# A change to a kernel

A Trainium2 kernel in raw Bass. Each change is traced through the code before it is run; then its result is given, and at the end why.

## The inputs

From the reference program:

~~~python
D_MODEL = 1024
BATCH = 1
SEQ = 256
DEPTH = 1
CTX_LEN = 256
GRID_W = 64
D_MIX = D_MODEL
RW_WIDTH = D_MIX // 2
RW_HEAD = 64
RW_HEADS = RW_WIDTH // RW_HEAD
DECAY_LORA = 64
AAA_LORA = 64
MLA_WIDTH = D_MIX - RW_WIDTH
MLA_HEADS = 8
QK_NOPE = 64
QK_ROPE = 32
QK_DIM = QK_NOPE + QK_ROPE
V_HEAD = MLA_WIDTH // MLA_HEADS
Q_LORA = 384
KV_LORA = 256
AXIS_DIM = QK_ROPE // 2
ROPE_THETA = 10000.0
Q_BLOCK = 128
NORM_EPS = 1e-6
LNX_EPS = 64e-5
ATTN_SCALE = QK_DIM ** -0.5
N_SHIFT = 3 * RW_WIDTH + 2 * DECAY_LORA + 2 * AAA_LORA
MLA_LAT = Q_LORA + KV_LORA + QK_ROPE
D_IN = N_SHIFT + RW_WIDTH + MLA_LAT + MLA_WIDTH
SPLITS = (N_SHIFT, N_SHIFT + RW_WIDTH, N_SHIFT + RW_WIDTH + MLA_LAT)
DEPTH_2 = 2
CHUNK = 64
SSM_WIDTH = D_MODEL // 4
SSM_GROUP = 16
SSM_GROUPS = SSM_WIDTH // SSM_GROUP
SSM_STATE = 64
GMLP_WIDTH = D_MODEL // 4
GMLP_HEADS = 4
GMLP_HEAD_DIM = GMLP_WIDTH // GMLP_HEADS
GMLP_WINDOW = 128
DIFF_WIDTH = D_MODEL // 2
DIFF_HEADS = 4
CONV_WIDTH = 3
def setup_inputs(seed=0):
    out = dict(first_inputs(seed))
    for name, value in second_inputs(seed + 1).items():
        if name != "x":
            out[name + "_2"] = value
    return out
def setup_inputs(seed=0):
    import zlib
    import numpy as np
    out = dict(_drawn_inputs(seed))
    spreads = {}
    factors = {'rw_w2': 8.0,
     'rw_a0': 7.277,
     'rw_kk': 5.737,
     'rw_ka': 6.059,
     'rw_lnx_g': 4.962,
     'rw_lnx_b': 8.0,
     'mla_q_norm_g': 8.0,
     'mla_kv_norm_g': 8.0,
     'mla_w_uq': 2.908,
     'ssm_a_re_2': 64.0,
     'ssm_a_im_2': 29.216,
     'ssm_log_dt_2': 29.504,
     'ssm_b_re_2': 40.856,
     'ssm_b_im_2': 43.128,
     'ssm_c_re_2': 40.608,
     'ssm_c_im_2': 41.2,
     'ssm_b_glu_2': 43.393,
     'gmlp_v_g_2': 5.746,
     'gmlp_b_s_2': 5.228,
     'q_norm_g_2': 4.509,
     'k_norm_g_2': 4.938,
     'subln_g_2': 4.937,
     'ffn_norm_g_2': 3.231,
     'conv_b_2': 3.173}
    for name, (base, spread) in spreads.items():
        noise = np.random.default_rng([zlib.crc32(name.encode()), seed]).standard_normal(out[name].shape)
        drawn = base * np.exp(spread * noise) if base else spread * noise
        out[name] = jnp.asarray(drawn.astype(out[name].dtype))
    for name, factor in factors.items():
        out[name] = (out[name] * factor).astype(out[name].dtype)
    return out
~~~

## The kernel

This version passes the check below. Parts that the changes do not touch are left out, as marked.

~~~python
from contextlib import ExitStack
from itertools import count as count_from
import math
import numpy as np
import concourse.bass as bass
from concourse import mybir
ALU = mybir.AluOpType
ACT = mybir.ActivationFunctionType
F32 = mybir.dt.float32
AX_X = mybir.AxisListType.X
MUL, ADD, SUB, MAX, POW = ALU.mult, ALU.add, ALU.subtract, ALU.max, ALU.pow
P = 128
D = 1024
SEQ = 256
KD = D // P
RW, HEAD, HEADS = 512, 64, 8
RB = RW // P
# ... lines 18 to 28 left out
FB = D_FF // P
# ... lines 30 to 33 left out
RING_1, RING_2 = 3, 4
# ... lines 35 to 42 left out
for table, rows in ((COLS_1, (("norm_g", 8), ("mu_prev", 14), ("mu_next", 14), ("w0", 8), ("a0", 8), ("kk", 4), ("ka", 4),
# ... lines 44 to 46 left out
    at = 0
# ... lines 48 to 52 left out
at = 0
# ... lines 54 to 96 left out
def weight_tiles(w):
    tiles = []
    def add(name, src, k, cols, at=0):
        s = src.rearrange("(k p) n -> p k n", p=P)
        half = (k + 1) // 2
# ... lines 102 to 111 stand in the diff
    add("ukv", w["mla_w_ukv"][0], 2, 1024)
    add("out_attention", w["w_out"][0, 512:1024, :], 4, 1024)
    add("out_recurrence", w["w_out"][0, 0:512, :], 4, 1024)
    fg = w["final_g"].rearrange("(o n) -> o n", o=1)
    tiles.append(("final_g", [((2048 + 512 * n, 2560 + 512 * n), None, fg[:, 512 * n:512 * n + 512].to_broadcast([P, 512])) for n in range(2)]))
    for l in range(DEPTH):
        for n, (a, b) in enumerate(((0, 256), (768, 1280), (1280, 1792), (256, 768), (1792, 2304))):
            add(("in2", l, n), w["w_in_2"][l, :, a:b], KD, b - a)
# ... lines 120 to 132 left out
PROJ = [[("w", 0, 0, 128, 512), ("a", 0, 128, 128, 512), ("g", 0, 256, 128, 256), ("g", 1, 384, 128, 256)],
# ... lines 134 to 138 left out
        [("gm", b, 128 * b, 128, 256) for b in range(4)]]
MU_BLOCK = {"r": 0, "k": 4, "v": 8, "w": 12, "a": 13}
SHIFTED = [(k, i) for tile in PROJ for k, i, *_ in tile if k in MU_BLOCK]
GATES = [(k, i) for tile in PROJ for k, i, *_ in tile if k in ("g", "gm")]
LATENTS = [(k, i) for tile in PROJ for k, i, *_ in tile if k in ("cq", "ckv", "kr")]
US = {key: n + 1 for n, key in enumerate(SHIFTED)}
ORDER = ((2, 3, 0, 1), (3, 2, 1, 0))
SCORES = [(0, (0, 1, 2, 3))] * 2 + [(1, (0, 1))] * 2 + [(1, (2, 3))] * 2
BLOCK = 32
# ... lines 148 to 154 stand in the diff
    tiles = weight_tiles(w)
    index = {name: n for n, (name, _) in enumerate(tiles)}
    first_2 = index[("in2", 0, 0)]
    slot_of, fills, replaces, owner, count = [], [], [], {}, {}
    for n, (name, _) in enumerate(tiles):
# ... lines 160 to 166 stand in the diff
        replaces.append(owner.get(s))
        owner[s] = n
    with ExitStack() as ctx:
        def sb(name, shape, dt=F32):
            return ctx.enter_context(nc.sbuf_tensor(name, shape, dt))
        con = sb("con", [P, N_CONST])
        ring = sb("ring", [P, RING_1 * SLOT])
        xc = sb("xc", [P, 4, D])
# ... lines 175 to 177 left out
        small = sb("small", [P, 512])
# ... lines 179 to 183 left out
        def take_work(at, *shape):
            n = int(np.prod(shape))
            assert at + n <= NW, (at, n)
            v = work[:, at:at + n]
            if len(shape) > 1:
                names = "abcd"[:len(shape)]
                v = v.rearrange(f"p ({' '.join(names)}) -> p {' '.join(names)}", **{k: m for k, m in zip(names, shape)})
            return v
        def C(name, n=P, rows=P):
            return con[0:rows, CONST[name]:CONST[name] + n]
        def col(name, n=1, i=0):
            a = COLS_1[name] + i
            return prm[:, a:a + n]
        bank = [ctx.enter_context(nc.psum_tensor(f"bank{b}", [P, 512], F32)) for b in range(8)]
        S = {n: ctx.enter_context(nc.semaphore(n)) for n in SEMAPHORES}
        bank_full = [ctx.enter_context(nc.semaphore(f"bank_full{b}")) for b in range(8)]
        bank_free = [ctx.enter_context(nc.semaphore(f"bank_free{b}")) for b in range(8)]
        slot_full = [ctx.enter_context(nc.semaphore(f"slot_full{s}")) for s in range(RING_2 + 2)]
        turns = {"short": 0, "long": 0}
        place = {}
        def turn(key, pool="short"):
            first, n = (0, 6) if pool == "short" else (6, 2)
            b, use = first + turns[pool] % n, turns[pool] // n
            turns[pool] += 1
            assert key not in place, key
            place[key] = (b, use + 1)
            return bank_free[b], use
        def bank_of(key):
            return bank[place[key][0]]
        def filling(key):
            return bank_full[place[key][0]], 1
        def when_full(key):
            return bank_full[place[key][0]], place[key][1]
        def emptying(key):
            return bank_free[place[key][0]], 1
        def when_empty(key):
            return bank_free[place[key][0]], place[key][1]
        vec_steps = count_from(1)
# ... lines 222 to 233 left out
        grw = take_work(9216, RB, SEQ)
        state = take_work(10240, 2, RB, 64)
        A0 = 10752
# ... lines 237 to 242 left out
        mod_rows = take_work(A0, 2 * D)
        kT = take_work(A0, HEADS, 512)
        gm = take_work(A0 + 4096, RB, SEQ)
        B0 = A0 + 5120
        hT = take_work(B0, KD, 512)
        junk = take_work(B0, D)
        xs = take_work(B0 + 4096, 4, D)
        sqk = take_work(B0 + 4096, RB, 512)
        rn = take_work(B0 + 6144, 512)
        ubuf = take_work(B0 + 8192, 2, 2, 258)
# ... lines 253 to 258 stand in the diff
        U0 = A0 + 11776
        vm = take_work(B0, 4, 512)
        qT = take_work(A0 + 7168, HEADS, SEQ)
        o_tok = take_work(A0 + 8192, 2, 512)
# ... lines 263 to 275 left out
        r_ch = take_work(A0 + 6144, 4, RB, P)
# ... lines 277 to 350 left out
        def shift_dest(key):
            kind, i = key
            return {"w": usw, "a": usa}[kind] if kind in "wa" else {"k": kb, "v": vb, "r": rb}[kind][:, i, :]
# ... lines 354 to 364 left out
        released = []
        @block.tensor
        def _(pe):
# ... lines 368 to 377 left out
            def weights_done(key=None, ins=None):
                if ins is not None:
                    ins.then_inc(S["weights_used"], 1)
                    partly[0] += 1
                released.append((bank_full[place[key][0]], place[key][1]) if ins is None else (S["weights_used"], partly[0]))
# ... lines 383 to 416 left out
            def modulation_rows(n):
                wt = weights(("ada", n), KD, 512)
                modulation_half(n, wt, 0)
                modulation_half(n, wt, 1)
            def modulation_columns(key, rows, n, ns):
                pe.wait_ge(*when_empty(("mod_row", n)))
                if n == ns[0]:
                    pe.wait_ge(*turn(key, "long"))
                b = bank_of(key)
                for m in range(4 * (n - ns[0]), 4 * (n - ns[0]) + 4):
# ... lines 427 to 433 stand in the diff
                b = bank_of(("hT", k))
# ... lines 435 to 451 stand in the diff
                    pe.wait_ge(*turn(("qT", j)))
                    b = bank_of(("qT", j))
                    for i in range(2):
# ... lines 455 to 483 left out
            def weigh_values(i):
                h, t = i // 2, i % 2
                pe.wait_ge(*when_empty(("pT", i)))
                if h == 0:
                    pe.wait_ge(*turn(("o", t), "long"))
# ... lines 489 to 512 left out
            def prepare(n):
# ... lines 514 to 520 left out
                def grams(kind, left, right):
                    for g in range(2):
                        pe.wait_ge(*turn((kind, n, g)))
# ... lines 524 to 577 left out
            def join_quarters(p):
# ... lines 579 to 583 left out
                for il in range(2):
                    for m in range(HEADS):
                        col = 32 * (8 * il + m)
# ... lines 587 to 599 left out
                for il in range(2):
                    for m in range(HEADS):
                        col = 32 * (8 * il + m)
# ... lines 603 to 689 left out
            def read_state(n):
# ... lines 691 to 695 left out
                for g in range(2):
# ... lines 697 to 699 left out
                    for j in range(4):
                        h = 2 * j + g
                        ins = mm(b[:, 64 * h:64 * h + 64], r_ch[lo:lo + 64, n - 4, j, :], state[lo:lo + 64, d, j, :],
# ... lines 703 to 705 left out
                    elif i == 3:
                        ins.then_inc(*filling(("y", c)))
            def project(wt, block):
                kind, i, off, rows, toks = block
# ... lines 710 to 717 stand in the diff
                if ks[0] == 0:
                    pe.wait_ge(*turn(("kr", 0)))
                b = bank_of(("kr", 0))
                for k in ks:
                    for t in range(4):
                        ins = mm(b[32 * t:32 * t + 32, 0:P], wt[:, k, 384:416], hT[:, k, P * t:P * t + P], start=(k == 0), stop=(k == KD - 1))
                if ks[-1] == KD - 1:
# ... lines 725 to 743 left out
            def spread_lengths(ks):
                pe.wait_ge(*when_empty("rn_T"))
                for k in ks:
                    pe.wait_ge(*turn(("kk_x", k)))
                    b = bank_of(("kk_x", k))
                    mm(b[:, :], C("expand", 512, 8)[:, P * k:P * k + P], rn[0:8, :], start=True, stop=True).then_inc(*filling(("kk_x", k)))
            def latent_sums(cs):
# ... lines 751 to 754 left out
                for c in cs:
                    sq, blocks, t = (sq_q, 3, c) if c < 2 else (sq_kv, 2, c - 2)
                    for k in range(blocks):
                        ins = mm(b[:, c:c + 1], sq[:, k, P * t:P * t + P], C("ones", 1), start=(k == 0), stop=(k == blocks - 1))
                if cs[-1] == 5:
                    ins.then_inc(*filling("lat_ssq"))
            for n in range(4):
                blocks = PROJ[n]
# ... lines 763 to 772 stand in the diff
                    at = 0
                    for l in range(DEPTH):
                        for j, rows in enumerate((COLS_2A["all"], COLS_2B["all"])):
                            ins = tr(b[:, at:at + rows], prow2[0:rows, 2 * l + j, :], ident[0:rows, 0:rows])
                            at += rows
                    ins.then_inc(*filling("prm2"))
            wt = weights(("in", 4), KD, 512)
            for t, block in enumerate(PROJ[4]):
# ... lines 781 to 1216 left out
        def _(act):
            A = nc.scalar
            for j, name in enumerate(("c", "c_ctx")):
                src = w[name].rearrange("a (k p) -> (a k) p", p=P) if name == "c" else w[name].rearrange("(k p) -> k p", p=P)
                act.dma_start(crow[8 * j:8 * j + 8, :], src).then_inc(S["crow"], 16)
# ... lines 1222 to 1226 left out
            for name, src in rows.items():
                n = src.shape[0] // P
                act.dma_start(prow[COLS_1[name]:COLS_1[name] + n, :], src.rearrange("(k p) -> k p", p=P)).then_inc(S["params_1"], 16)
            act.wait_ge(S["crow"], 32)
            A.activation(cth[0:16, :], crow[0:16, :], ACT.Tanh, scale=0.5).then_inc(S["c_tanh"], 1)
            def take_row(n):
                act.wait_ge(*when_full(("mod_row", n)))
                b = bank_of(("mod_row", n))
                A.activation(mod_rows[:, 512 * n:512 * n + 512], b[:, :], ACT.Copy).then_inc(*emptying(("mod_row", n)))
            act.wait_ge(S["x_in"], 32)
# ... lines 1237 to 1257 stand in the diff
            sq_done = 0
            for n, blocks in enumerate(PROJ[:6]):
                for at, (kind, i, off, rows_, toks) in enumerate(blocks if n < 5 else (blocks[0], blocks[1], blocks[3], blocks[2])):
                    if n == 4:
                        act.wait_ge(*when_full(("vtok", at)))
                        b = bank_of(("vtok", at))
                        A.activation(vtok[:, at, :], b[:, :], ACT.Copy).then_inc(*emptying(("vtok", at)))
                    key = (kind, i)
                    act.wait_ge(*when_full(key))
                    b = bank_of(key)
                    if kind in MU_BLOCK:
                        m = MU_BLOCK[kind] + i
                        if shifted >= 2:
# ... lines 1271 to 1286 stand in the diff
                    else:
                        lat, sq, g = (lat_q, sq_q, "q_g") if kind == "cq" else (lat_kv, sq_kv, "kv_g")
                        A.activation(lat[:, i, 0:toks], b[:, 0:toks], ACT.Copy, scale=col(g, 1, i))
                        A.activation(sq[:, i, 0:toks], b[:, 0:toks], ACT.Square).then_inc(*emptying(key))
                    if kind == "v":
                        act.wait_ge(S["kkf"], i + 1)
                        A.activation(sqk[:, i, :], kk[:, i, :], ACT.Square).then_inc(S["kk_sq"], 1)
            def gate_tanh(i):
                q = len(GATES) - 4 + i
                act.wait_ge(*when_full(GATES[q]))
                act.wait_ge(*when_empty(GATES[q - 2]))
                A.activation(gtmp[:, q % 2, :], bank_of(GATES[q])[:, 0:SEQ], ACT.Tanh, scale=0.5).then_inc(S["g_tanh"], 1)
# ... lines 1299 to 1313 left out
            def growths(n):
                d = n % 2
                act.wait_ge(S["decays"], n + 1)
                A.activation(small[:, 8 * n:8 * n + 8], small[:, 132 + 8 * d:140 + 8 * d], ACT.Exp, scale=-0.5 * DECAY).then_inc(S["ends"], 1)
                A.activation(E0, LL if d == 0 else thws[1], ACT.Exp, scale=0.5 * DECAY if d == 0 else -0.5 * DECAY).then_inc(S["e_made"], 1)
                if n:
                    act.wait_ge(*when_full(("at", n - 1)))
                A.activation(a_ch, thws[0] if d == 0 else LL, ACT.Exp, scale=-0.5 * DECAY if d == 0 else 0.5 * DECAY).then_inc(S["a_made"], 1)
            def read_growths(n):
                d = n % 2
                A.activation(r_ch[:, n - 4], LL if d == 0 else thws[1], ACT.Exp, scale=-0.5 * DECAY if d == 0 else 0.5 * DECAY).then_inc(S["r_grown"], 1)
            def take_blocks(n):
                for g in range(2):
# ... lines 1327 to 1332 left out
                    A.activation(nt_sb[:, 4 * g:4 * g + 4, :].rearrange("p a b -> p (a b)"), b[:, :], ACT.Copy).then_inc(*emptying(key))
            def take_products(n):
# ... lines 1335 to 1337 left out
                A.activation(factor(n)[:, :, 0:64].rearrange("p (g j) c -> p j g c", g=2), b[:, :].rearrange("p (j g c) -> p j g c", j=4, g=2), ACT.Copy).then_inc(*emptying(key))
                if n < 6:
                    for key, dst in (("bt", b_tok(n)), ("kt", k_tok(n))):
                        act.wait_ge(*when_full((key, n)))
                        b = bank_of((key, n))
                        A.activation(dst, b[:, :], ACT.Copy).then_inc(*emptying((key, n)))
            def take_keyed_values(n):
# ... lines 1345 to 1347 left out
                A.activation(factor(n)[:, :, 64:128], b[:, :].rearrange("p (m c) -> p m c", m=8), ACT.Copy).then_inc(*emptying(key))
# ... lines 1349 to 1373 left out
            def take_keys_values(t, j):
                act.wait_ge(*when_full(("kv", t, j)))
                b = bank_of(("kv", t, j))
                src = b[:, :].rearrange("p (h n) -> p h n", h=4)
# ... lines 1378 to 1522 left out
            for l in range(DEPTH):
# ... lines 1524 to 1622 left out
                def score_weights(n):
# ... lines 1624 to 1628 left out
                    for a, h in enumerate(heads):
                        q = 8 * t + 4 * c + h
                        ins = A.activation(probs[t][:, h, c, :], b[:, keys * a:keys * a + keys], ACT.Exp,
                                           bias=small[:, 16 + q:17 + q], scale=1.0, accum_out=small[:, 32 + q:33 + q])
# ... lines 1633 to 1648 left out
                for j in range(2):
                    act.wait_ge(*when_full(("doT", l, j)))
                    b = bank_of(("doT", l, j))
                    A.activation(mixT[:, 4 + 2 * j:6 + 2 * j, :].rearrange("p a b -> p (a b)"), b[:, :], ACT.Copy, scale=small[:, 366:367]).then_inc(*emptying(("doT", l, j)))
# ... lines 1653 to 1657 left out
                def gelu_part(m):
                    act.wait_ge(S["gelu_in"], FB * l + m + 1)
                    A.activation(ge[:, m % 2, 1, :], ge[:, m % 2, 0, :], ACT.Tanh, scale=GELU_C).then_inc(S["gelu_tanh"], 1)
                for m in range(FB):
# ... lines 1662 to 1664 left out
                    for half in range(2):
                        ins = A.activation(cv[:, m % 2, half, :], hp[:, m % 2, half, 2:SEQ + 2], ACT.Identity, scale=k2(l, "conv2", 1, FB * half + m),
                                           bias=k2(l, "conv_b", 1, FB * half + m))
# ... lines 1668 to 1672 left out
        def _(vec):
            V = nc.vector
            TS, TT, STT, TC = V.tensor_scalar, V.tensor_tensor, V.scalar_tensor_tensor, V.tensor_copy
# ... lines 1676 to 1680 left out
            STT(out=crow[0:16, :], in0=cth[0:16, :], scalar=1.0, in1=crow[0:16, :], op0=ADD, op1=MUL).then_inc(S["c_silu"], 1)
            vec.wait_ge(*when_full("ccol"))
            b = bank_of("ccol")
            vec.wait_ge(S["cc_zero"], 1)
            TS(cc[:, :, 0:2], b[:, 0:16].rearrange("p (j k) -> p k j", j=2), 0.5, None, MUL).then_inc(*emptying("ccol"))
            vec.wait_ge(S["x_in"], 32)
            for t in range(2, 4):
                STT(out=xs[:, t, :], in0=xc[:, t, :], scalar=1.0, in1=xc[:, t, :], op0=MUL, op1=MUL, accum_out=small[:, 112 + t:113 + t]).then_inc(S["ssq_ctx"], 1)
            vec.wait_ge(S["ssq_ctx"], 2)
            vec.wait_ge(S["ssq"], 2)
            TS(small[:, 116:120], small[:, 112:116], 1.0 / D, EPS, MUL, ADD).then_inc(S["var_1"], 1)
            def take_row(n, dst):
                vec.wait_ge(*when_full(("mod_row", n)))
                b = bank_of(("mod_row", n))
                TC(dst, b[:, :]).then_inc(*emptying(("mod_row", n)))
            vec.wait_ge(S["rstd_1"], 1)
            for t in range(4):
                TS(xs[:, t, :], xc[:, t, :], small[:, 116 + t:117 + t], None, MUL).then_inc(S["xs"], 1)
            for k in range(1, KD, 2):
                vec.wait_ge(*when_full(("hT", k)))
                b = bank_of(("hT", k))
                TC(hT[:, k, :], b[:, :]).then_inc(*emptying(("hT", k)))
            vec.wait_ge(*when_full("prm"))
            b = bank_of("prm")
            TC(prm[:, 0:COLS_1["all"]], b[:, 0:COLS_1["all"]]).then_inc(*emptying("prm"))
            vec.wait_ge(*when_empty("prm"))
            TT(small[:, 72:86], col("mu_prev", 14), col("mu_next", 14), ADD).then_inc(S["vec_step"], 1)
            vec.wait_ge(S["vec_step"], next(vec_steps))
            TS(small[:, 72:86], small[:, 72:86], -1.0, 1.0, MUL, ADD).then_inc(S["vec_step"], 1)
            vec.wait_ge(S["vec_step"], next(vec_steps))
            TS(small[:, 88:104], col("w0", 16), 0.5, None, MUL).then_inc(S["vec_step"], 1)
            vec.wait_ge(S["vec_step"], next(vec_steps))
# ... lines 1713 to 1737 stand in the diff
                    key = (kind, i)
                    if kind in MU_BLOCK:
                        m, segs = MU_BLOCK[kind] + i, toks // SEQ
                        vec.wait_ge(*when_empty(key))
                        dst = shift_dest(key)[:, 0:toks].rearrange("p (s n) -> p s n", s=segs)
                        u = ubuf[:, shifted % 2, 0:segs, :]
                        STT(out=dst, in0=u[:, :, 0:SEQ], scalar=col("mu_prev", 1, m), in1=dst, op0=MUL, op1=ADD).then_inc(S["vec_step"], 1)
                        vec.wait_ge(S["vec_step"], next(vec_steps))
                        STT(out=dst, in0=u[:, :, 2:SEQ + 2], scalar=col("mu_next", 1, m), in1=dst, op0=MUL, op1=ADD).then_inc(S["us"], 1)
                        shifted += 1
                        if kind == "k":
# ... lines 1749 to 1760 stand in the diff
                if blocks is PROJ[3]:
                    vec.wait_ge(*when_full("kk_len"))
                    b = bank_of("kk_len")
                    TS(small[:, 256:288], b[:, 0:32], 1e-24, None, MAX).then_inc(*emptying("kk_len"))
            take_row(4, gate_rows[:, 0:512])
            vec.wait_ge(*when_full("rn_T"))
            b = bank_of("rn_T")
            TC(rn[0:8, :], b[0:8, :]).then_inc(*emptying("rn_T"))
            for k in range(RB):
                vec.wait_ge(*when_full(("kk_x", k)))
                b = bank_of(("kk_x", k))
                TT(kk[:, k, :], kk[:, k, :], b[:, :], MUL).then_inc(*emptying(("kk_x", k)))
# ... lines 1773 to 1779 stand in the diff
                v = v.rearrange("p h (a f n) -> p h a f n", a=2, f=2)
                cs, sn = (C(name, 32)[:, 16 * t:16 * t + 16].rearrange("p (o a n) -> p o a n", o=1, a=2).to_broadcast([P, n, 2, 8]) for name in ("cos_ax", "sin_ax"))
                r = [rtmp[:, q, 0:16 * n].rearrange("p (h a n) -> p h a n", h=n, a=2) for q in range(4)]
# ... lines 1783 to 1806 left out
            def take_outputs():
                for j in range(2):
                    vec.wait_ge(*when_full(("oT", j)))
                    b = bank_of(("oT", j))
                    STT(out=mixT[:, 4 + 2 * j:6 + 2 * j, :].rearrange("p a b -> p (a b)"), in0=b[:, :], scalar=0.5,
                        in1=gm[:, 2 * j:2 * j + 2, :].rearrange("p a b -> p (a b)"), op0=MUL, op1=MUL).then_inc(*emptying(("oT", j)))
            def masked(dst, key, mask):
                vec.wait_ge(*when_full(key))
                b = bank_of(key)
                TT(dst, b[:, :].rearrange("p (a b) -> p a b", a=4), rep(C(mask), 4), MUL).then_inc(*emptying(key))
# ... lines 1817 to 1822 left out
            def center(n):
                d = n % 2
                dec = small[:, 132 + 8 * d:140 + 8 * d]
                TC(dec[:, 0:4], LL[:, :, 63]).then_inc(S["vec_step"], 1)
# ... lines 1827 to 1832 left out
                STT(out=thw, in0=LL, scalar=-1.0, in1=thw, op0=ADD, op1=SUB).then_inc(S["decays"], 1)
            def rates(n):
# ... lines 1835 to 1841 left out
                STT(out=b_ch, in0=thas[n % 2], scalar=1.0, in1=kk[:, :, tok], op0=ADD, op1=MUL).then_inc(S["vec_step"], 1)
# ... lines 1843 to 1846 left out
                if n >= 4:
                    if n < 6:
                        TC(kds[:, :, tok], k_ch).then_inc(S["vec_step"], 1)
# ... lines 1850 to 2020 left out
            def maxima_between(step):
                at = (3, 4, 8, 10, 12, 14, 16, 18, 21, 23, 24, 26, 28, 30, 34, 37)
# ... lines 2023 to 2183 left out
                V.tensor_reduce(mean, y0, AX_X, ADD).then_inc(S["vec_step"], 1)
# ... lines 2185 to 2189 left out
                V.tensor_reduce(var, q3, AX_X, ADD).then_inc(S["vec_step"], 1)
# ... lines 2191 to 2237 left out
            for l in range(DEPTH):
# ... lines 2239 to 2295 left out
                    V.tensor_reduce(small[:, a:a + 8], sq2[:, t, :].rearrange("p (h n) -> p h n", h=8), AX_X, ADD).then_inc(S["qk_sum"], 1)
# ... lines 2297 to 2391 left out
                    V.tensor_reduce(small[:, a:a + 4], rot.rearrange("p a b -> p (a b)").rearrange("p (h n) -> p h n", h=4), AX_X, ADD).then_inc(S["vec_step"], 1)
# ... lines 2393 to 2450 left out
                def gate_part(m):
                    vec.wait_ge(S["gelu_tanh"], FB * l + m + 1)
                    p = m % 2
                    STT(out=ge[:, p, 1, :], in0=ge[:, p, 1, :], scalar=1.0, in1=cv[:, p, 0, :], op0=ADD, op1=MUL).then_inc(S["vec_step"], 1)
                    vec.wait_ge(S["vec_step"], next(vec_steps))
                    STT(out=actT[:, m, :], in0=ge[:, p, 1, :], scalar=0.5, in1=cv[:, p, 1, :], op0=MUL, op1=MUL).then_inc(S["act_T"], 1)
# ... lines 2457 to 2491 left out
        @block.gpsimd
        def _(pool):
            G = nc.gpsimd
# ... lines 2495 to 2500 stand in the diff
            G.memset(ubuf[:, :, :, SEQ + 1], 0.0).then_inc(S["pads"], 1)
            pool.wait_ge(S["first_consts"], 16)
            pool.wait_ge(S["var_1"], 1)
            rsqrt(small[:, 116:120], small[:, 116:120]).then_inc(S["rstd_1"], 1)
# ... lines 2505 to 2507 left out
            rsqrt(small[:, 126:132], small[:, 120:126]).then_inc(S["rstd_lat"], 1)
            off_steps = count_from(1)
            for n in range(8):
# ... lines 2511 to 2513 left out
                if d == 0:
# ... lines 2515 to 2517 left out
                    for q in range(4):
                        rows = slice(32 * q, 32 * q + 32)
                        G.tensor_copy(sq_c[rows, :].rearrange("p (t n) -> p n t", t=32)[:, first_instance(n):first_instance(n) + 8, :], nt_sb[rows, :, rows]).then_inc(S["off_step"], 1)
                        pool.wait_ge(S["off_step"], next(off_steps))
                for half in range(2):
                    lo, hi = 64 * half + 32 * d, 64 * half + 32 * (1 - d)
                    G.tensor_copy(offs[p][lo:lo + 32, il, :, 0:32], nt_sb[lo:lo + 32, :, hi:hi + 32]).then_inc(S["off_step"], 1)
                    pool.wait_ge(S["off_step"], next(off_steps))
                lo, hi = 64 * d, 64 * (1 - d)
                G.tensor_copy(offs[p][lo:lo + 64, il, :, 32:96], nt_sb[lo:lo + 64, :, hi:hi + 64]).then_inc(S["off_made"], 1)
                pool.wait_ge(S["off_made"], n + 1)
            def raw_angles(l):
                pool.wait_ge(S["u_theta"], l + 1)
                G.tensor_tensor(ang, small[:, 448:456].rearrange("p (c o) -> p c o", o=1).to_broadcast([P, ST, SEQ]),
                                     C("time", SEQ).rearrange("p (o n) -> p o n", o=1).to_broadcast([P, ST, SEQ]), MUL).then_inc(S["angle_raw"], 1)
# ... lines 2533 to 2538 left out
            rsqrt(small[:, 244:248], small[:, 240:244]).then_inc(S["rstd_f"], 1)
            for l in range(DEPTH):
                if l:
                    raw_angles(l)
                    pool.wait_ge(S["var_a"], 2 * l)
                    rsqrt(small[:, 258:260], small[:, 256:258]).then_inc(S["scale_a"], 1)
                def heads_rstd(i):
                    pool.wait_ge(S["qk_var"], 4 * l + i + 1)
                    rsqrt(small[:, 296 + 8 * i:304 + 8 * i], small[:, 264 + 8 * i:272 + 8 * i]).then_inc(S["qk_rstd"], 1)
                for s in range(ST):
                    if s in (2, 4, 6):
                        heads_rstd(s // 2 - 1)
                    pool.wait_ge(S["scanned"], ST * l + s + 1)
                    if s >= 4:
                        pool.wait_ge(S["rotated_used"], (ST - 1) * l + s - 3)
                    elif s >= 2:
                        pool.wait_ge(S["rotated"], 2 * (ST * l + s))
                    g = gs[:, s % 2, :]
                    G.tensor_tensor(turned_states[s % 4][:, 0, :], g, csc[:, s, 1:3, :].rearrange("p a b -> p (a b)"), MUL).then_inc(S["rotated"], 1)
                    G.tensor_tensor(turned_states[s % 4][:, 1, :], g, csc[:, s, 0:2, :].rearrange("p a b -> p (a b)"), MUL).then_inc(S["rotated"], 1)
# ... lines 2559 to 2566 left out
                rsqrt(small[:, 258:260], small[:, 256:258]).then_inc(S["scale_a"], 1)
                G.memset(hp[:, :, :, 0:2], 0.0).then_inc(S["hp_pads"], 1)
# ... lines 2569 to 2584 left out
                        sp.dma_start(tile[r:r + src.shape[0], :], src).then_inc(S["params_2"], 16)
# ... lines 2586 to 2664 left out
~~~

## The check

Each version is built for the chip and then run in the instruction-level simulator with its race detector on. The run must end, and the outputs must be finite and agree with the reference within bounds. A version can fail by a data race, a semaphore race, a deadlock, NaN or inf, wrong values, a read of memory that it has not written, or a refusal by the build. The simulator fills memory that was never written with NaN and refuses most reads of bytes that still belong to an earlier tile. The race detector takes semaphore waits and drains, with what follows from them, as order. Queue order serves between TensorE's matmuls and transposes, except in the row-tile case below; on another engine it does not order a compute instruction's write after an earlier compute instruction's read, whatever the distance. It also counts as data races, when nothing orders them, two engines on one PSUM bank and 32-partition quadrant, reads included; two matmuls from different row tiles of one tiling mode into one bank and quadrant; and two Pool instructions in which different Q7 cores both read or both write the same 16 partitions, the cores being counted from each operand's start partition. A wait on an engine's compute instruction covers its earlier compute instructions. Most reads of SBUF or PSUM bytes last written under another tensor's name are refused, padding included.

## Change 1, to the kernel above

~~~diff
--- before.py
+++ after.py
@@ -102,10 +102,13 @@
         tiles.append((name, [((at, at + half * cols), (half, cols), s[:, 0:half, :]), ((at + half * cols, at + k * cols), (k - half, cols), s[:, half:k, :])]))
     def add_ada(n):
         add(("ada", n), w["ada_w"][0, :, 512 * n:512 * n + 512], KD, 512)
-    for n in range(4):
+    for n in (2, 3):
         add_ada(n)
     for n, (a, b) in enumerate(((1536, 2048), (512, 1024), (1024, 1536), (0, 512), (2048, 2560), (2560, 2976), (2976, 3488))):
         add(("in", n), w["w_in"][0, :, a:b], KD, b - a)
+        if n == 0:
+            add_ada(0)
+            add_ada(1)
         if n in (4, 5):
             add_ada(n)
     add("uq", w["mla_w_uq"][0], 3, 768, SLOT - 3 * 768)
@@ -148,7 +151,7 @@
 SEMAPHORES = """a_bar_sc act_T cc_zero first_consts hT_even hT_odd ssq_ctx angle angle_raw b_spread a_made bk_ch block_T bonus_in c0 c_masked cv_made c_silu c_tanh consts crow d_bias d_hat
  d_rstd d_var d_w decays derived dt_exp e_made ends g_tanh gelu_in gelu_tanh h0 hp_pads k_tok kk_rn kk_sq kkf
  lam_exp lam_sum lora lw_in k_rate maps_used m_bias mix_gmlp mix_rw mix_ssm mod_cols off_made off_step out_done p2_load pads
- params_1 params_2 q_tok qk_rot qk_rstd qk_sum qk_taken qk_turned qk_var r_ch r_grown rk_used rotated rotated_used rstd_1 rstd_f rstd_lat scale_a scanned
+ params_1 params_2 q_tok qk_rot qk_rstd qk_sum qk_taken qk_turned qk_var r_ch r_grown rk_used rotated rotated_used rstd_1 rstd_f rstd_lat scale_a scanned late_bias late_gates
  sine ssq ssq_a ssq_f t64_diag turns_abs t_inv tables u_theta us var_1 var_a var_f vec_step vg_n vg_rstd vg_var weights_used
  x1 x_again x_in xs y_cubic y_gelu y_half y_hat y_rstd y_tanh y_var z_f""".split()
 def build(nc, w, consts, out):
@@ -160,7 +163,7 @@
         if n >= first_2:
             s = (3, 1, 0, 2)[(n - first_2) % RING_2]
         else:
-            s = {"uq": 2, "ukv": RING_2 + 1, "out_attention": RING_2, "out_recurrence": 1, "final_g": 2}.get(name, n % RING_1)
+            s = {"uq": 2, "ukv": RING_2 + 1, "out_attention": RING_2, "out_recurrence": 1, "final_g": 2}.get(name, n % RING_1 if n > 4 else (n + 2) % RING_1)
         slot_of.append(s)
         count[s] = count.get(s, 0) + 1
         fills.append(count[s])
@@ -253,6 +256,7 @@
         gtmp = take_work(B0 + 9224, 2, SEQ)
         crow, cth = take_work(B0 + 9736, P), take_work(B0 + 9864, P)
         cc = turned[:, :].rearrange("p (k n) -> p k n", k=KD)
+        shift_c = take_work(A0 + 11776 + 6400, 256).rearrange("p (k n) -> p k n", k=KD)
         prow = take_work(B0 + 9992, P)
         prow2 = take_work(B0 + 10120, 4, P)
         lora = take_work(29576, 2, 512)
@@ -427,7 +431,7 @@
                     ins = mm(b[:, 2 * m:2 * m + 2], rows[:, P * m:P * m + P], C("row_sel", 2), start=True, stop=True)
                 if n == ns[-1]:
                     ins.then_inc(*filling(key))
-            modulation_rows(0)
+            modulation_rows(2)
             pe.wait_ge(S["xs"], 4)
             for k in range(KD):
                 pe.wait_ge(*turn(("hT", k)))
@@ -435,17 +439,13 @@
                 for t in range(4):
                     ins = tr(b[:, P * t:P * t + P], xs[:, t, P * k:P * k + P], ident)
                 ins.then_inc(*filling(("hT", k)))
-            modulation_rows(1)
-            modulation_columns("mod", mod_rows, 0, range(4))
-            modulation_rows(2)
-            modulation_columns("mod", mod_rows, 1, range(4))
+            modulation_rows(3)
+            modulation_columns("mod_scale", mod_rows[:, D:2 * D], 2, range(2, 4))
+            modulation_columns("mod_scale", mod_rows[:, D:2 * D], 3, range(2, 4))
             pe.wait_ge(S["params_1"], 16 * 13)
             pe.wait_ge(*turn("prm"))
             b = bank_of("prm")
             tr(b[:, 0:COLS_1["all"]], prow[0:COLS_1["all"], :], ident[0:COLS_1["all"], 0:COLS_1["all"]]).then_inc(*filling("prm"))
-            modulation_columns("mod", mod_rows, 2, range(4))
-            modulation_rows(3)
-            modulation_columns("mod", mod_rows, 3, range(4))
             def query_heads(pairs):
                 pe.wait_ge(S["q_tok"], 2)
                 for j in pairs:
@@ -710,8 +710,8 @@
                 pe.wait_ge(*turn((kind, i)))
                 b = bank_of((kind, i))
                 for k in range(KD):
-                    if kind == "w":
-                        pe.wait_ge(S[("hT_even", "hT_odd")[k % 2]], k // 2 + 1)
+                    if (kind, i) in (("w", 0), ("k", 0)):
+                        pe.wait_ge(S[("hT_even", "hT_odd")[k % 2]], k // 2 + (1 if kind == "w" else 5))
                     ins = mm(b[0:rows, 0:toks], wt[:, k, off:off + rows], hT[:, k, 0:toks], start=(k == 0), stop=(k == KD - 1))
                 ins.then_inc(*filling((kind, i)))
             def key_rope_part(wt, ks):
@@ -763,10 +763,30 @@
                 wt = weights(("in", n), KD, 512)
                 for i, block in enumerate(blocks):
                     project(wt, block)
+                    if n == 0 and i % 2:
+                        modulation_rows(i // 2)
                     if n == 3 and i in (1, 2):
                         key_lengths((2 * i - 2, 2 * i - 1))
-                weights_done(blocks[-1][0:2])
                 if n == 0:
+                    for i in range(2):
+                        modulation_columns("mod_shift", mod_rows, i, range(2))
+                    pe.wait_ge(*when_empty("mod_shift"))
+                    pe.wait_ge(*turn("bias_row", "long"))
+                    b = bank_of("bias_row")
+                    for half in range(2):
+                        for q in range(4):
+                            ins = mm(b[32 * q:32 * q + 32, :], shift_c[:, 2 * q + half, :], wt[:, 2 * q + half, :], start=(half == 0), stop=(half == 1))
+                    ins.then_inc(*filling("bias_row"))
+                    released.insert(index[("in", 0)], (bank_full[place["bias_row"][0]], place["bias_row"][1]))
+                    pe.wait_ge(*when_empty("bias_row"))
+                    pe.wait_ge(*turn("bias", "long"))
+                    b = bank_of("bias")
+                    for m in range(4):
+                        ins = mm(b[:, 2 * m:2 * m + 2], mod_rows[:, D + P * m:D + P * m + P], C("row_sel", 2), start=True, stop=True)
+                    ins.then_inc(*filling("bias"))
+                else:
+                    weights_done(blocks[-1][0:2])
+                if n == 1:
                     pe.wait_ge(S["params_2"], 16 * 24)
                     pe.wait_ge(*turn("prm2"))
                     b = bank_of("prm2")
@@ -1237,21 +1257,32 @@
             for t in range(2):
                 A.activation(junk, xc[:, t, :], ACT.Square, accum_out=small[:, 112 + t:113 + t]).then_inc(S["ssq"], 1)
                 act.wait_ge(S["ssq"], t + 1)
-            take_row(0)
+            take_row(2)
             for k in range(0, KD, 2):
                 act.wait_ge(*when_full(("hT", k)))
                 b = bank_of(("hT", k))
                 A.activation(hT[:, k, :], b[:, :], ACT.Copy).then_inc(*emptying(("hT", k)))
-            take_row(1)
-            take_row(2)
             take_row(3)
             act.wait_ge(S["mod_cols"], 1)
             for k in range(0, KD, 2):
                 act.wait_ge(*when_empty(("hT", k)))
                 for j in range(2):
                     h = hT[:, k, SEQ * j:SEQ * j + SEQ]
-                    ins = A.activation(h, h, ACT.Identity, bias=small[:, 32 + 8 * j + k:33 + 8 * j + k], scale=small[:, 16 + 8 * j + k:17 + 8 * j + k])
+                    ins = A.activation(h, h, ACT.Copy, scale=small[:, 16 + 8 * j + k:17 + 8 * j + k])
                 ins.then_inc(S["hT_even"], 1)
+            take_row(0)
+            take_row(1)
+            act.wait_ge(*when_empty("mod_shift"))
+            act.wait_ge(*when_full(("g", 1)))
+            for k in range(0, KD, 2):
+                act.wait_ge(S["hT_even"], k // 2 + 1)
+                for j in range(2):
+                    h = hT[:, k, SEQ * j:SEQ * j + SEQ]
+                    ins = A.activation(h, h, ACT.Identity, bias=small[:, 32 + 8 * j + k:33 + 8 * j + k])
+                ins.then_inc(S["hT_even"], 1)
+                if k == 2:
+                    act.wait_ge(*when_full("bias_row"))
+                    A.activation(mod_rows[:, D:D + 512], bank_of("bias_row")[:, :], ACT.Copy).then_inc(*emptying("bias_row"))
             act.wait_ge(S["pads"], 1)
             act.wait_ge(S["c0"], 1)
             shifted = gated = 0
@@ -1271,16 +1302,28 @@
                             act.wait_ge(S["us"], shifted - 1)
                         segs = toks // SEQ
                         src = b[:, 0:toks].rearrange("p (s n) -> p s n", s=segs)
-                        A.activation(ubuf[:, shifted % 2, 0:segs, 1:SEQ + 1], src, ACT.Copy)
-                        A.activation(shift_dest(key), b[:, 0:toks], ACT.Identity, scale=small[:, 72 + m:73 + m]).then_inc(*emptying(key))
+                        if n == 0:
+                            act.wait_ge(S["late_bias"], 1)
+                            for j in range(2):
+                                A.activation(ubuf[:, shifted % 2, j, 1:SEQ + 1], src[:, j, :], ACT.Identity, bias=small[:, 384 + 2 * at + j:385 + 2 * at + j])
+                                ins = A.activation(shift_dest(key)[:, SEQ * j:SEQ * j + SEQ], src[:, j, :], ACT.Identity, scale=small[:, 72 + m:73 + m],
+                                                   bias=small[:, 392 + 2 * at + j:393 + 2 * at + j])
+                            ins.then_inc(*emptying(key))
+                        else:
+                            A.activation(ubuf[:, shifted % 2, 0:segs, 1:SEQ + 1], src, ACT.Copy)
+                            A.activation(shift_dest(key), b[:, 0:toks], ACT.Identity, scale=small[:, 72 + m:73 + m]).then_inc(*emptying(key))
                         shifted += 1
                         if kind == "w":
                             act.wait_ge(S["us"], US[key])
                             A.activation(usw, usw, ACT.Tanh).then_inc(S["lw_in"], 1)
                     elif kind in ("g", "gm"):
                         if gated >= 2:
-                            act.wait_ge(*when_empty(GATES[gated - 2]))
-                        A.activation(gtmp[:, gated % 2, :], b[:, 0:SEQ], ACT.Tanh, scale=0.5).then_inc(S["g_tanh"], 1)
+                            act.wait_ge(S["late_gates"], gated - 1) if gated < 4 else act.wait_ge(*when_empty(GATES[gated - 2]))
+                        if n == 0:
+                            A.activation(grw[:, i, :], b[:, 0:SEQ], ACT.Identity, bias=small[:, 384 + 2 * at:385 + 2 * at])
+                            A.activation(gtmp[:, gated % 2, :], b[:, 0:SEQ], ACT.Tanh, scale=0.5, bias=small[:, 396 + i:397 + i]).then_inc(*emptying(key))
+                        else:
+                            A.activation(gtmp[:, gated % 2, :], b[:, 0:SEQ], ACT.Tanh, scale=0.5).then_inc(S["g_tanh"], 1)
                         gated += 1
                     elif kind == "kr":
                         A.activation(krT[:, 0:P], b[:, 0:P], ACT.Copy).then_inc(*emptying(key))
@@ -1713,25 +1756,44 @@
             TS(small[:, 104:108], col("ka", 4), 0.5, None, MUL).then_inc(S["vec_step"], 1)
             vec.wait_ge(S["vec_step"], next(vec_steps))
             TS(small[:, 108:112], col("ka", 4), -0.5, 1.0, MUL, ADD).then_inc(S["c0"], 1)
-            vec.wait_ge(*when_full("mod"))
-            b = bank_of("mod")[:, 0:32].rearrange("p (m j) -> p j m", j=2)
+            vec.wait_ge(*when_full("mod_scale"))
+            b = bank_of("mod_scale")[:, 0:16].rearrange("p (m j) -> p j m", j=2)
             for j in range(2):
-                TT(small[:, 32 + 8 * j:40 + 8 * j], b[:, j, 0:8], col("ada_b", 8), ADD).then_inc(S["vec_step"], 1)
-                vec.wait_ge(S["vec_step"], next(vec_steps))
-                ins = TT(small[:, 16 + 8 * j:24 + 8 * j], b[:, j, 8:16], col("ada_b", 8, 8), ADD)
-            ins.then_inc(*emptying("mod"))
-            vec.wait_ge(*when_empty("mod"))
-            STT(out=small[:, 16:24], in0=small[:, 16:24], scalar=1.0, in1=col("norm_g", 8), op0=ADD, op1=MUL).then_inc(S["vec_step"], 1)
-            vec.wait_ge(S["vec_step"], next(vec_steps))
-            ins = STT(out=small[:, 24:32], in0=small[:, 24:32], scalar=1.0, in1=col("norm_g", 8), op0=ADD, op1=MUL)
+                ins = TT(small[:, 16 + 8 * j:24 + 8 * j], b[:, j, :], col("ada_b", 8, 8), ADD)
+            ins.then_inc(*emptying("mod_scale"))
+            vec.wait_ge(*when_empty("mod_scale"))
+            for j in range(2):
+                ins = STT(out=small[:, 16 + 8 * j:24 + 8 * j], in0=small[:, 16 + 8 * j:24 + 8 * j], scalar=1.0, in1=col("norm_g", 8), op0=ADD, op1=MUL)
             ins.then_inc(S["mod_cols"], 1)
             vec.wait_ge(S["mod_cols"], 1)
             for k in range(1, KD, 2):
                 vec.wait_ge(*when_empty(("hT", k)))
                 for j in range(2):
                     h = hT[:, k, SEQ * j:SEQ * j + SEQ]
-                    ins = TS(h, h, small[:, 16 + 8 * j + k:17 + 8 * j + k], small[:, 32 + 8 * j + k:33 + 8 * j + k], MUL, ADD)
+                    ins = TS(h, h, small[:, 16 + 8 * j + k:17 + 8 * j + k], None, MUL)
                 ins.then_inc(S["hT_odd"], 1)
+            vec.wait_ge(*when_full("mod_shift"))
+            vec.wait_ge(S["cc_zero"], 1)
+            b = bank_of("mod_shift")[:, 0:16].rearrange("p (m j) -> p j m", j=2)
+            for j in range(2):
+                TT(shift_c[:, :, j], b[:, j, :], col("ada_b", 8), ADD)
+                ins = TT(small[:, 32 + 8 * j:40 + 8 * j], b[:, j, :], col("ada_b", 8), ADD)
+            ins.then_inc(*emptying("mod_shift"))
+            vec.wait_ge(*when_empty("mod_shift"))
+            vec.wait_ge(*when_full(("g", 1)))
+            for k in range(1, KD, 2):
+                vec.wait_ge(S["hT_odd"], k // 2 + 1)
+                for j in range(2):
+                    h = hT[:, k, SEQ * j:SEQ * j + SEQ]
+                    ins = TS(h, h, small[:, 32 + 8 * j + k:33 + 8 * j + k], None, ADD)
+                ins.then_inc(S["hT_odd"], 1)
+            vec.wait_ge(*when_full("bias"))
+            TC(small[:, 384:392], bank_of("bias")[:, 0:8]).then_inc(*emptying("bias"))
+            vec.wait_ge(*when_empty("bias"))
+            for at in range(2):
+                m = MU_BLOCK["wa"[at]]
+                TS(small[:, 392 + 2 * at:394 + 2 * at], small[:, 384 + 2 * at:386 + 2 * at], small[:, 72 + m:73 + m], None, MUL)
+            TS(small[:, 396:398], small[:, 388:392].rearrange("p (i j) -> p j i", j=2)[:, 0, :], 0.5, None, MUL).then_inc(S["late_bias"], 1)
             shifted = gated = 0
             for blocks in PROJ[:5]:
                 for kind, i, off, rows_, toks in blocks:
@@ -1749,12 +1811,16 @@
                             vec.wait_ge(S["us"], US[key])
                             TS(kk[:, i, :], kb[:, i, :], col("kk", 1, i), None, MUL).then_inc(S["kkf"], 1)
                     elif kind in ("g", "gm"):
-                        vec.wait_ge(*when_full(key))
-                        b = bank_of(key)
                         gated += 1
-                        vec.wait_ge(S["g_tanh"], gated)
-                        STT(out=(grw if kind == "g" else gm)[:, i, :], in0=gtmp[:, (gated - 1) % 2, :], scalar=1.0, in1=b[:, 0:SEQ], op0=ADD, op1=MUL).then_inc(*emptying(key))
-                if blocks is PROJ[0]:
+                        if gated <= 2:
+                            vec.wait_ge(*when_empty(key))
+                            STT(out=grw[:, i, :], in0=gtmp[:, gated - 1, :], scalar=1.0, in1=grw[:, i, :], op0=ADD, op1=MUL).then_inc(S["late_gates"], 1)
+                        else:
+                            vec.wait_ge(*when_full(key))
+                            b = bank_of(key)
+                            vec.wait_ge(S["g_tanh"], gated - 2)
+                            STT(out=(grw if kind == "g" else gm)[:, i, :], in0=gtmp[:, (gated - 1) % 2, :], scalar=1.0, in1=b[:, 0:SEQ], op0=ADD, op1=MUL).then_inc(*emptying(key))
+                if blocks is PROJ[1]:
                     vec.wait_ge(*when_full("prm2"))
                     b = bank_of("prm2")
                     TC(prm2[:, 0:430], b[:, 0:430]).then_inc(*emptying("prm2"))
@@ -1773,7 +1839,7 @@
             def close_gate(i):
                 q = len(GATES) - 4 + i
                 vec.wait_ge(*when_full(GATES[q]))
-                vec.wait_ge(S["g_tanh"], q + 1)
+                vec.wait_ge(S["g_tanh"], q - 1)
                 STT(out=gm[:, i, :], in0=gtmp[:, q % 2, :], scalar=1.0, in1=bank_of(GATES[q])[:, 0:SEQ], op0=ADD, op1=MUL).then_inc(*emptying(GATES[q]))
             def rotate(v, t):
                 n = v.shape[1]
@@ -2495,6 +2561,7 @@
             def rsqrt(out_, in_):
                 rows, n = in_.shape
                 return G.tensor_tensor(out_, in_, C("negpow", 1, rows).to_broadcast([rows, n]), POW)
+            G.memset(shift_c, 0.0)
             G.memset(cc, 0.0).then_inc(S["cc_zero"], 1)
             G.memset(small[:, 383:384], math.pi / 2.0)
             G.memset(ubuf[:, :, :, 0], 0.0)
~~~

### Trace

1. Hunks in order.
 - Weight tiles: order becomes ada2, ada3, in0, ada0, ada1, in1, and so on.
 - Semaphores: `late_bias` and `late_gates` are added.
 - Ring slots: `(n + 2) % RING_1` for n ≤ 4.
 - New buffer: `shift_c`, 256 columns of `work`.
 - PE front: rows 2 and 3, then `mod_scale`, then `prm`. The waits in `project` change.
 - PE PROJ[0]: interleaved `modulation_rows(0/1)`, then `mod_shift`, `bias_row`, `bias`. `prm2` moves to n == 1.
 - ACT: hT is scaled in one pass and gets its bias in a second. PROJ[0] evacuates with biases, and `g_tanh` is no longer raised for g0 and g1.
 - Vector: the matching halves, `small[384:398]`, the gates, and `prm2` after PROJ[1].
 - Pool: memset of `shift_c`.

2. Ring slots. n = 0..4 take slots 2, 0, 1, 2, 0, and n = 5, 6, 7 (in1, in2, in3) take 2, 0, 1. So ada0 replaces ada2, ada1 replaces ada3, in1 replaces ada0, in2 replaces ada1 and in3 replaces in0. Is `released` still aligned with tile indices? At the insert it holds ada2, ada3, ada0, ada1, provided each `modulation_rows` appends one entry (`modulation_half` is left out). `released.insert(index[("in", 0)], ...)` inserts at 2, giving ada2, ada3, in0, ada0, ada1. The entry stored is the fill of `bias_row`, the last reader of in0's tile. Slot 1 is therefore not refilled under that matmul. The body of `weights` is left out; its calls keep the tile order.

3. Short banks. PROJ[0] now takes turns w, a, mod_row0, g0, g1, mod_row1. w, a, g0 and g1 are not emptied until `late_bias`. Could the PE block on a bank it holds itself? These are six turns on six banks, all distinct. Their previous occupants are the last six turns: four hT turns, mod_row3 and prm. ACT and Vector empty those before waiting for anything from PROJ[0]. The next turn, k0, waits for w's bank, and by then the PE has issued `bias`, so nothing circular remains.

4. Long banks. `mod_scale` and `mod_shift` take the two banks, then `bias_row` reuses the first and `bias` the second. `bias_row` waits through `turn` for the emptying of `mod_scale`. `bias` waits for that of `mod_shift`. No engine reads a bank while the PE refills it.

5. Wait chain. ACT: take_row(2), even hT, take_row(3), `mod_cols`, scaling (hT_even 1..4), take_row(0), take_row(1), `mod_shift` emptied, g1 full, bias pass. PE: w needs hT_even/odd up to 4, which scaling supplies before ACT's take_row(0). Vector empties `prm`, makes `mod_cols`, scales, then waits for `mod_shift`, whose rows ACT has copied. `bias_row` needs `when_empty("mod_shift")`, raised by Vector before its own g1 wait. ACT copies `bias_row` at k == 2, the PE fills `bias`, and Vector raises `late_bias`. ACT's w block waits for `late_bias` only after that copy. There is no cycle.

6. hT written while read? The bias pass rewrites hT in place. Both engines wait for `when_full(("g", 1))`, and g1 is the last projection of PROJ[0]. The Trainium skill states that matmuls complete in program order, so w, a and g0 have been read too. Each engine waits for its own first pass (`k // 2 + 1`). ("k", 0) then waits for `k // 2 + 5`: k = 0 → 5, k = 2 → 6, k = 6 → 8, with eight increments in all. The line of PROJ[1] is left out; column range 512:1024 is the key range, so its blocks are k, and k0 coming first is consistent with that.

7. `mod_rows[:, D:D + 512]` is overwritten by the `bias_row` copy. Its previous reader is the `mod_scale` matmul; Vector waited for that bank, then raised `mod_cols`, on which ACT waited. The `bias` matmuls wait for `when_empty("bias_row")`, so they see the new bytes.

8. `shift_c`: who writes columns 2..31 of each block? Pool's memset, which precedes the one raising `cc_zero`; Vector waits `S["cc_zero"], 1` before writing columns 0 and 1, and the PE waits on Vector's emptying of `mod_shift`. Every column is written and ordered. Its address is 10752 + 18176 = 28928 to 29184, below `lora` at 29576 and above `prow2`, which ends at 15872 + 10120 + 512 = 26504. Other aliases lie in left-out lines; later ACT or Vector writes follow `late_bias`.

9. The `bias_row` matmul: K = 128, M = 32, output `b[32 * q:32 * q + 32, :]`, 512 fp32 columns, one bank. Each quadrant gets its own `start`. Per the Trainium skill the clear covers the bank in the written quadrants only, so the four groups do not disturb each other. All share one full row tile, so there is no row-tile conflict. Row 32q + j holds the partial sum over two k blocks; `row_sel` sums the four, as for modulation rows.

10. Values. `small[384 + 2m + j]` is shift_j @ W for column block m. w and a are blocks 0 and 1, g0 and g1 are 2 and 3, matching `at`. ubuf receives b + bias. The destination receives centre·b + centre·bias through `small[392 + 2 * at + j]`. Gates use j = 0: `small[396:398]` is half of columns 388 and 390, giving tanh(0.5(b + bias)). grw becomes (1 + tanh)(b + bias). These equal the former results up to rounding.

11. Gate counts. The code orders g0, g1, later g blocks, then the four gm blocks. For gated = 2 and 3 ACT waits for `late_gates` 1 and 2, freeing the two gtmp halves. `g_tanh` starts with the third gate, so Vector's `gated - 2` is 1 there, and `close_gate` at q = 4 waits for 3, the fifth gate's count. For g0 and g1 Vector waits for `when_empty(key)`, attached to the later tanh, which covers the grw write before it.

12. Removed Vector waits. Three `vec_step` increments go with three waits, so the iterator stays aligned. The STTs over `small[16:32]` follow `when_empty("mod_scale")`; TS into 392 and 396 follows `when_empty("bias")`. Same-engine reads are therefore fenced.

13. `prm2` after PROJ[1] comes later on both PE and Vector, so its order matches. Its turn follows k0..k3 and reuses g1's bank, which ACT empties. Other uses of `small[384:398]` are in left-out lines.

14. Weighing. No printed line yields a fault. The riskiest new access is the in-place bias on hT, closed by `when_full(("g", 1))` together with the `k // 2 + 5` waits. What remains is unseen aliasing of `shift_c`, `small[384:398]` and prow2's longer life. The forecast is that the version passes.

Verdict before the run: it passes the check (chance of passing: 82 in 100).

### Result

The version passed the check.

## Why change 1 passed

A near version deadlocked:

~~~text
DeadlockException: Deadlock detected!
simulate(): machine quiescent with 40 timeline(s) still parked — deadlock:
  core 0 I-220: parked on SemWait { wait: SyncWait { sync_type: semaphore, id: 223, ant_name: Some("bank_free7"), wait_mode: sem_ge_imm, wait_value: Some(1), wait_reg: None }, receive_overhead_ns: 29 }
  core 0 I-4403: parked on SemWait { wait: SyncWait { sync_type: semaphore, id: 176, ant_name: Some("late_bias"), wait_mode: sem_ge_imm, wait_value: Some(1), wait_reg: None }, receive_overhead_ns: 8 }
[cut]
~~~

From that version to this one:

~~~diff
--- before.py
+++ after.py
@@ -152,5 +152,5 @@
  d_rstd d_var d_w decays derived dt_exp e_made ends g_tanh gelu_in gelu_tanh h0 hp_pads k_tok kk_rn kk_sq kkf
  lam_exp lam_sum lora lw_in k_rate maps_used m_bias mix_gmlp mix_rw mix_ssm mod_cols off_made off_step out_done p2_load pads
- params_1 params_2 q_tok qk_rot qk_rstd qk_sum qk_taken qk_turned qk_var r_ch r_grown rk_used rotated rotated_used rstd_1 rstd_f rstd_lat scale_a scanned shift_cols late_bias late_gates
+ params_1 params_2 q_tok qk_rot qk_rstd qk_sum qk_taken qk_turned qk_var r_ch r_grown rk_used rotated rotated_used rstd_1 rstd_f rstd_lat scale_a scanned late_bias late_gates
  sine ssq ssq_a ssq_f t64_diag turns_abs t_inv tables u_theta us var_1 var_a var_f vec_step vg_n vg_rstd vg_var weights_used
  x1 x_again x_in xs y_cubic y_gelu y_half y_hat y_rstd y_tanh y_var z_f""".split()
@@ -771,5 +771,5 @@
                     for i in range(2):
                         modulation_columns("mod_shift", mod_rows, i, range(2))
-                    pe.wait_ge(S["shift_cols"], 1)
+                    pe.wait_ge(*when_empty("mod_shift"))
                     pe.wait_ge(*turn("bias_row", "long"))
                     b = bank_of("bias_row")
@@ -1273,5 +1273,5 @@
             take_row(0)
             take_row(1)
-            act.wait_ge(S["shift_cols"], 1)
+            act.wait_ge(*when_empty("mod_shift"))
             act.wait_ge(*when_full(("g", 1)))
             for k in range(0, KD, 2):
@@ -1779,6 +1779,6 @@
                 TT(shift_c[:, :, j], b[:, j, :], col("ada_b", 8), ADD)
                 ins = TT(small[:, 32 + 8 * j:40 + 8 * j], b[:, j, :], col("ada_b", 8), ADD)
-            ins.then_inc(S["shift_cols"], 1)
-            vec.wait_ge(S["shift_cols"], 1)
+            ins.then_inc(*emptying("mod_shift"))
+            vec.wait_ge(*when_empty("mod_shift"))
             vec.wait_ge(*when_full(("g", 1)))
             for k in range(1, KD, 2):
~~~

The place where the near version broke is the long-bank pool of two banks, 6 and 7, now taken four times by the end of `PROJ[0]`: `mod_scale`, `mod_shift`, `bias_row`, `bias`. By the code of `turn`, the third waits for `bank_free6` at 1 and the fourth for `bank_free7` at 1. The latter is raised only by `ins.then_inc(*emptying("mod_shift"))`.

The near version put `ins.then_inc(S["shift_cols"], 1)` there, so the bank was read but never handed back. The message fits: one instruction is parked on `bank_free7` at 1, likely TensorE at `pe.wait_ge(*turn("bias", "long"))`. Another is parked on `late_bias` at 1; the only printed wait on it is ScalarE's `act.wait_ge(S["late_bias"], 1)`. VectorE raises `late_bias` only after `vec.wait_ge(*when_full("bias"))`, and bank 7 is never filled for `bias`.

In this version the single increment serves both ends: it frees bank 7 and satisfies the three `when_empty("mod_shift")` waits. The deciding rule comes from the code: every turn on a bank after its first needs the previous holder's emptying. The message confirms it.

The trace in hindsight. The forecast was right. Step 4 decided it: "`bias` waits for that of `mod_shift`" is the dependency the near version broke, and step 5 followed the same chain to `late_bias`. Steps 2, 3, 6 and 13 lean on left-out lines: `weights`, the pool used by `modulation_half`, and the blocks of PROJ[1]. Step 11's "fifth gate" also needs eight entries in GATES. The pass settles, for the simulator, the doubts over `shift_c`, `small[384:398]` and the longer life of `prow2`. It settles nothing about the chip, where the version was not run.

To carry over. When a change adds turns to a rotating PSUM pool or replaces a bank-release increment with another semaphore, check that every earlier holder of each bank still raises the release that the next turn counts.
